# A change to a kernel

A Trainium2 kernel in Tile. Each change is traced through the code before it is run; then its result is given, and at the end why.

## The inputs

From the reference program:

~~~python
D_MODEL = 1024
BATCH = 1
SEQ = 512
DEPTH = 2
CHUNK = 64
N_META = 16
N_HEADS_A = 8
HEAD_DIM = 64
D_A = N_HEADS_A * HEAD_DIM
N_IDX_HEADS = 8
IDX_DIM = HEAD_DIM
TOPK_MAX = 256
POOL_WINDOWS = (2, 4, 8, 16)
N_POOL_GROUPS = len(POOL_WINDOWS)
D_B = D_MODEL // 2
POOL_GROUP_DIM = D_B // N_POOL_GROUPS
Q_BLOCK = 128
ROPE_THETA = 10000.0
EPS = 1e-6
NEG_INF = -1e30
IN_WIDTHS = (D_A, HEAD_DIM, HEAD_DIM, D_A, D_B, D_B, N_IDX_HEADS * IDX_DIM, IDX_DIM, N_IDX_HEADS, 2 * D_MODEL)
D_IN = sum(IN_WIDTHS)
kernel_name = 'hybrid_dsa_pool_gated_block'
_drawn_inputs = setup_inputs
def setup_inputs(seed: int = 0) -> dict:
    key = jax.random.key(seed)
    ks = jax.random.split(key, 12)
    def nrm(k, shape, scale):
        return scale * jax.random.normal(k, shape, jnp.float32)
    return {
        'x': nrm(ks[0], (BATCH, SEQ, D_MODEL), 1.0),
        'meta_tokens': nrm(ks[1], (N_META, D_MODEL), 1.0),
        'norm_gain': 1.0 + nrm(ks[2], (DEPTH, D_MODEL), 0.05),
        'w_in': nrm(ks[3], (DEPTH, D_MODEL, D_IN), D_MODEL ** -0.5),
        'q_norm_gain': 1.0 + nrm(ks[4], (DEPTH, HEAD_DIM), 0.05),
        'k_norm_gain': 1.0 + nrm(ks[5], (DEPTH, HEAD_DIM), 0.05),
        'pool_w': nrm(ks[6], (DEPTH, N_POOL_GROUPS, POOL_GROUP_DIM, POOL_GROUP_DIM), POOL_GROUP_DIM ** -0.5),
        'pool_b': nrm(ks[7], (DEPTH, D_B), 0.02),
        'pool_scale': 1.0 + nrm(ks[8], (DEPTH, D_B), 0.1),
        'w_branch_a': nrm(ks[9], (DEPTH, D_A, D_MODEL), D_A ** -0.5),
        'w_branch_b': nrm(ks[10], (DEPTH, D_B, D_MODEL), D_B ** -0.5),
        'w_out': nrm(ks[11], (DEPTH, D_MODEL, D_MODEL), D_MODEL ** -0.5),
    }
def setup_inputs(seed=0):
    import zlib
    import numpy as np
    out = dict(_drawn_inputs(seed))
    spreads = {}
    factors = {'q_norm_gain': 8.0, 'k_norm_gain': 8.0, 'pool_b': 6.016}
    for name, (base, spread) in spreads.items():
        noise = np.random.default_rng([zlib.crc32(name.encode()), seed]).standard_normal(out[name].shape)
        drawn = base * np.exp(spread * noise) if base else spread * noise
        out[name] = jnp.asarray(drawn.astype(out[name].dtype))
    for name, factor in factors.items():
        out[name] = (out[name] * factor).astype(out[name].dtype)
    return out
~~~

## The kernel

This version passes the check below. Parts that the changes do not touch are left out, as marked.

~~~python
from collections import deque
from contextlib import ExitStack
import concourse.bass as bass
import concourse.tile as tile
from concourse import mybir
from concourse._compat import with_exitstack
F32 = mybir.dt.float32
F32R = mybir.dt.float32r
AF = mybir.ActivationFunctionType
OP = mybir.AluOpType
AX = mybir.AxisListType
def mark(label):
    pass
D = 1024
KT = D // 128
T = 528
NM = 16
NH = 8
HD = 64
EPS = 1e-6
BIG = 1e30
TAKEN = -3e38
IDX_SCALE = (NH ** -0.5) * (HD ** -0.5)
TOK = [(0, 16), (16, 128), (144, 128), (272, 128), (400, 128)]
# ... lines 25 to 45 stand in the diff
    def bank(tag, dt=F32):
        return psum.tile([128, 512], dt, tag=tag, name=tag, bufs=BANKS[tag])
    def w_rows(w, c0, cols):
        return w.rearrange("(k p) e -> p k e", p=128)[:, :, c0:c0 + cols]
    chunks = []
    for l in range(2):
        wi = w_rows(w_in[l], 0, w_in.shape[2])
        chunks.append([(wi[:, :, 512:640], 0), (wi[:, :, 2688:2816], 128)])
# ... lines 54 to 60 left out
    raws, ready = {}, {}
    def w_load():
# ... lines 63 to 66 left out
        kt = chunks[c][0][0].shape[1]
        cols = 2048 // kt
        raws[c] = []
        for s in range(2):
            r = wpool.tile([128, kt // 2, cols], F32, tag="raw", name="raw", bufs=3)
            for src, o in chunks[c]:
                nc.sync.dma_start(r[:, :, o:o + src.shape[2]], src[:, s * kt // 2:(s + 1) * kt // 2, :])
            raws[c].append(r)
    prep_q = deque()
    def w_prep_enqueue():
        c = W["prep"]
        if c >= len(chunks):
            return
        W["prep"] += 1
        kt = chunks[c][0][0].shape[1]
        cols = 2048 // kt
# ... lines 83 to 98 stand in the diff
    def chunk():
        flush_prep()
        c = W["use"]
        W["use"] += 1
        w = ready.pop(c)
        w_prep_enqueue()
        return w
    pend = deque()
    fill = deque()
    count = [0]
    rate = [1]
    def later(fn, n=2):
        pend.append((count[0] + n, fn))
    def pump(n=1):
        for _ in range(n):
            while fill:
                try:
                    next(fill[0])
                    break
# ... lines 118 to 144 stand in the diff
    def drain():
        while fill:
            pump()
    warm = one.tile([128, 1], F32, name="warm")
    ones = one.tile([128, 1], F32, name="ones")
    dve.memset(ones, 1.0)
    act.activation(warm, ones, AF.Exp)
# ... lines 152 to 154 left out
    xt = one.tile([128, 4, D], F32, tag="C", name="xt")
# ... lines 156 to 172 left out
    ctab = consts[:, 328:648].rearrange("p (t d) -> p t d", t=5)
    stab = consts[:, 648:968].rearrange("p (t d) -> p t d", t=5)
# ... lines 175 to 178 left out
    parT = one.tile([128, 32], F32, name="parT")
    psc = one.tile([128, 8], F32, name="psc")
    res = one.tile([128, KT, T], F32, name="res")
# ... lines 182 to 185 left out
    wab = one.tile([128, 4, NH], F32, name="wab")
    wsg = one.tile([128, 4, NH], F32, name="wsg")
    Cq = one.tile([128, 5, 64], F32, name="Cq")
    Sq = one.tile([128, 5, 64], F32, name="Sq")
# ... lines 190 to 192 left out
    def small(n, name):
        return tmp.tile([128, n], F32, tag=f"sm{n}", name=name, bufs=6)
    def tables(l):
        gk = tmp.tile([128, 64], F32, tag="gk", name="gk", bufs=1)
        gp.tensor_scalar(gk, gains[:, 1, l], -0.125, None, op0=OP.mult)
        gq = gains[:, 0, l]
        def bc(g):
            return g[:, None, :].to_broadcast([128, 5, 64])
        def sw(g):
            return g.rearrange("p (a d) -> p a d", a=2)[:, None, ::-1, :].to_broadcast([128, 5, 2, 32])
        s4 = stab.rearrange("p t (a d) -> p t a d", a=2)
        for tab, g, w in ((Ck, gk, Sk), (Cq, gq, Sq)):
            gp.tensor_tensor(tab, ctab, bc(g), op=OP.mult)
            gp.tensor_tensor(w.rearrange("p t (a d) -> p t a d", a=2), s4, sw(g), op=OP.mult)
    def inv_rms(o, i, n):
        gp.tensor_scalar(o, i, 1.0 / n, EPS, op0=OP.mult, op1=OP.add)
        gp.tensor_tensor(o, o, mhalf[:o.shape[0], :1].to_broadcast(list(o.shape)), op=OP.pow)
    HT = {}
    def norm_half(l, hf, rstd):
        a, n = (0, HB) if hf == 0 else (HB, T - HB)
        rb = bank("a")
        for t in ((0, 1, 2) if hf == 0 else (3, 4)):
            s, m = TOK[t]
            pe.transpose(rb[:, s - a:s - a + m], rstd[:m, t:t + 1].to_broadcast([m, 128]), ident[:m, :m])
# ... lines 217 to 228 stand in the diff
        o = s - hf * HB
        hi, lo = HT[hf]
        ps = bank("d")
        for k in range(KT):
            for j, (h, ww) in enumerate(((hi, w[0]), (hi, w[1]), (lo, w[0]))):
                pe.matmul(ps[:m, :256], h[:, k, o:o + m], ww[:, k, :], start=k == 0 and j == 0,
                          stop=k == KT - 1 and j == 2)
        return ps
    def dense(w, mt_, hf, o, n, rhs, kt=KT):
        ps = bank("d")
        hi, lo = rhs
        wh, wl = w
        for k in range(kt):
            lh, ll = wh[:, k, mt_ * 128:(mt_ + 1) * 128], wl[:, k, mt_ * 128:(mt_ + 1) * 128]
            for j, (a, b) in enumerate(((lh, hi), (lh, lo), (ll, hi))):
                pe.matmul(ps[:, :n], a, b[:, k, o:o + n], start=k == 0 and j == 0, stop=k == kt - 1 and j == 2)
        return ps
    def swapped(ap, h):
        return ap.rearrange("p (h a d) -> p h a d", h=h, a=2)[:, :, ::-1, :]
    def kv_post(l, t, ps):
        s, m = TOK[t]
        p2 = ps[:m, :256].rearrange("p (g c) -> p g c", g=2)[:, :, 0:64]
        sq = tmp.tile([128, 64], F32, tag="tt", name="sq", bufs=6)
        ss = small(1, "ss")
        act.activation(sq[:m], ps[:m, 0:64], AF.Square, accum_out=ss[:m])
        rk = small(1, "rk")
        inv_rms(rk[:m], ss[:m], HD)
        t1 = tmp.tile([128, HB], F32, tag="tt", name="t1", bufs=6)
        t2 = tmp.tile([128, HB], F32, tag="tt", name="t2", bufs=6)
        v1 = t1[:m, :128].rearrange("p (g d) -> p g d", g=2)
        for g, (C, S) in enumerate(((Ck, Sk), (ctab, stab))):
            dve.tensor_tensor(v1[:, g], p2[:, g], C[:m, t], op=OP.mult)
            dve.tensor_tensor(t2[:m, 64 * g:64 * g + 64].rearrange("p (a d) -> p a d", a=2),
                              p2[:, g].rearrange("p (a d) -> p a d", a=2)[:, ::-1, :],
                              S[:m, t].rearrange("p (a d) -> p a d", a=2), op=OP.mult)
        if t:
            act.activation(V[:, t - 1, :], ps[:, 64:128], AF.Copy, scale=0.5)
            act.activation(wab[:, t - 1], ps[:, 192:200], AF.Abs, scale=IDX_SCALE)
            act.activation(wsg[:, t - 1], ps[:, 192:200], AF.Sign)
        else:
            act.activation(VM, ps[:m, 64:128], AF.Copy, scale=0.5)
            def meta_values():
                rp = bank("a")
                pe.matmul(rp[:, :64], repl, VM, start=True, stop=True)
# ... lines 273 to 285 stand in the diff
                pe.transpose(tp[:, j * 128:j * 128 + m], ks[:m, j, :], identr[:m, :m])
# ... lines 287 to 299 stand in the diff
            ss = small(4, "ss4")
# ... lines 301 to 324 stand in the diff
        for hh in range(4):
            h = 4 * g + hh
            r = tmp.tile([128, 544], F32, tag="L", name="r", bufs=LB)
            for o, w in KPARTS[i]:
                ps = bank("a")
                pe.matmul(ps[:, :w], qS[:, hh, :], KI[0][:, 0, o:o + w], start=True, stop=False)
# ... lines 331 to 355 stand in the diff
            dve.tensor_scalar(SC[i], SC[i], TAKEN, BIG, op0=OP.not_equal, op1=OP.mult)
            if i == 0:
                dve.memset(SC[0][0:64, n - 64:n], BIG)
        yield
    QS = {}
    SIL = {}
    split_q = []
    def attention(ensure):
# ... lines 364 to 390 stand in the diff
                dve.tensor_scalar(pms[i][:, 2 * j + hh, :], L[hh][:, 0:16], rs[:, hh:hh + 1], None, op0=OP.mult)
            st[u] = L
        def turn(u):
            i = u // 4
            L = st[u]
            pts = []
            for b0 in range(1, i + 2, 2):
                bs = [b for b in (b0, b0 + 1) if b <= i + 1]
                tp = bank("a")
                for x_, b in enumerate(bs):
                    for p in range(2):
                        c = (2 * x_ + p) * 128
                        pe.transpose(tp[:, c:c + 128], L[p][:, TOK[b][0]:TOK[b][0] + 128], ident)
                pt = tmp.tile([128, 4, 128], F32, tag="P", name="pt", bufs=3)
                act.copy(pt[:, :2 * len(bs)], tp[:, :256 * len(bs)].rearrange("p (a c) -> p a c", c=128))
                pts.append((bs, pt))
            st[u] = pts
        def values(u):
            i, j = divmod(u, 4)
            if j == 0:
                pvs[i] = bank("v")
            for bs, pt in st.pop(u):
                for x_, b in enumerate(bs):
                    for p in range(2):
                        pe.matmul(pvs[i][64 * p:64 * p + 64, j * 128:(j + 1) * 128], V[:, b - 1, :],
                                  pt[:, 2 * x_ + p, :], start=j == 0 and b == 1, stop=False, skip_group_check=True)
        def meta_turn(i):
            tp = bank("a")
            pe.transpose(tp[:, :128], pms[i].rearrange("p h c -> p (h c)"), ident)
            pt = tmp.tile([128, 128], F32, tag="ptm", name="ptm", bufs=1)
            act.copy(pt, tp[:, :128])
            pms[i] = pt
        def meta_values(i):
# ... lines 424 to 441 stand in the diff
                    meta_turn(u // 4)
            yield
    def meta_attn(qm):
        ps = bank("a")
# ... lines 446 to 451 stand in the diff
        act.activation(lt[:, :16], ps[:, :16], AF.Exp, scale=-1.0, bias=mn, accum_out=sm)
        yield
        rs = small(1, "mrs")
        dve.reciprocal(rs, sm)
        dve.tensor_scalar(lt[:, :16], lt[:, :16], rs, None, op0=OP.mult)
        yield
# ... lines 458 to 468 stand in the diff
        yield
    ss0 = one.tile([128, 5], F32, name="ss0")
    rstd = one.tile([128, 5], F32, name="rstd0")
    dve.memset(ss0, 1.0)
    junk = one.tile([128, D], F32, tag="Ahi", name="junk")
    junk2 = one.tile([128, D], F32, tag="D", name="junk2")
    def x_half(hf):
        a, n = (0, HB) if hf == 0 else (HB, T - HB)
        ts_ = (0, 1, 2) if hf == 0 else (3, 4)
        for t in ts_:
            s, m = TOK[t]
            src = mt if t == 0 else xt[:, t - 1, :]
            if t:
                act.activation(junk[:m], src, AF.Square, accum_out=ss0[:m, t:t + 1])
            else:
                dve.scalar_tensor_tensor(junk2[:m], src, 1.0, src, op0=OP.mult, op1=OP.mult,
                                         accum_out=ss0[:m, t:t + 1])
        c = slice(0, 3) if hf == 0 else slice(3, 5)
        inv_rms(rstd[:, c], ss0[:, c], D)
        for k in range(KT):
            tp = bank("d" if k % 2 else "a")
            for t in ts_:
                s, m = TOK[t]
                src = mt if t == 0 else xt[:, t - 1, :]
                pe.transpose(tp[:, s - a:s - a + m], src[:, k * 128:(k + 1) * 128], ident[:m, :m])
            (act.copy if k % 2 else dve.tensor_copy)(res[:, k, a:a + n], tp[:, :n])
    mark("start")
    tp = bank("a")
    pe.transpose(tp[:, :32], par, ident[:32, :32])
    dve.tensor_copy(parT, tp[:, :32])
    dve.tensor_scalar(psc, parT[:, 24:32], 0.5, None, op0=OP.mult)
    w_prep_enqueue()
    x_half(0)
    flush_prep()
    norm_half(0, 0, rstd)
    def second_half():
        x_half(1)
        tables(0)
        norm_half(0, 1, rstd)
    hooks = {2: second_half}
    for l in range(2):
        full = [(0, 0, HB, 0), (1, HB, T - HB, 0)]
        halves = full if l == 0 else [(0, 16, HB - 16, 16), (1, HB, T - HB, 0)]
        mark(f"{l}kv")
        wk = chunk()
        flush_prep()
# ... lines 515 to 535 stand in the diff
        mark(f"{l}qidx")
        w = chunk()
        for t in range(1, 5):
            index_queries(t, 1, w)
            group_done()
        if l == 0:
            qm = one.tile([128, NH, 16], F32R, name="qm")
        def queries(g):
            mark(f"{l}q")
            w = chunk()
            for t in range(0 if l == 0 else 1, 5):
                if t == 0:
# ... lines 548 to 554 stand in the diff
        for c in range(2):
            w = chunk()
            for mi in range(2):
                j = 2 * c + mi
                for hf, a, n, o in halves:
# ... lines 560 to 587 stand in the diff
                j = 2 * c + mi
                u = tmp.tile([128, 544], F32, tag="L", name="u", bufs=LB)
                gp.memset(u[:, 0:16], 0.0)
                for hf, a, n, o in full:
# ... lines 592 to 610 stand in the diff
        SIL["a"] = sa
        for c in range(2):
            w = chunk()
            for mi in range(2):
                j = 2 * c + mi
                for hf, a, n, o in halves:
# ... lines 617 to 623 stand in the diff
            tables(1)
        mark(f"{l}mergeb")
        zb = one.tile([128, KT, T], F32, tag="C", name="zb")
        ta = {}
        def merge(w, j0, dst):
            for mi in range(2):
                j = j0 + mi
                if dst is None:
                    ta[j] = tmp.tile([128, T], F32, tag="B", name="ta", bufs=9)
                for hf, a, n, o in halves:
                    ps = dense(w, mi, hf, o, n, HT[hf])
                    act.activation(ta[j][:, a:a + n] if dst is None else dst[:, j, a:a + n], ps[:, :n], AF.Tanh,
                                   scale=0.5)
# ... lines 637 to 664 stand in the diff
        for c in range(2):
            w = chunk()
            for mi in range(4):
                j = 4 * c + mi
# ... lines 669 to 675 stand in the diff
        alo = one.tile([128, 4, T], F32R, tag="Alo", name="alo")
        def splits():
# ... lines 678 to 690 stand in the diff
            nn = HB if hf == 0 else T - HB
            Z[hf] = (one.tile([128, KT, nn], F32R, tag=f"h{hf}hi", name=f"z{hf}hi"),
                     one.tile([128, KT, nn], F32R, tag=f"h{hf}lo", name=f"z{hf}lo"))
        for c in range(2):
            w = chunk()
            for mi in range(4):
                j = 4 * c + mi
                for hf, a, n, o in halves:
                    ps = dense(w, mi, hf, a, n, (ahi, alo), kt=4)
                    d = ta[j][:, a:a + n]
                    dve.scalar_tensor_tensor(d, d, 1.0, ps[:, :n], op0=OP.add, op1=OP.mult)
                    dve.tensor_add(d, d, zb[:, j, a:a + n])
                    act.copy(Z[hf][0][:, j, o:o + n], d)
                    gp.tensor_sub(Z[hf][1][:, j, o:o + n], d, f(Z[hf][0][:, j, o:o + n]))
# ... lines 705 to 707 left out
        if l == 0:
            sq = tmp.tile([128, 544], F32, tag="L", name="sqs", bufs=LB)
# ... lines 710 to 712 left out
            def out_group(w, mi, j, halves):
                for hf, a, n, o in halves:
                    ps = dense(w, mi, hf, o, n, Z[hf])
                    d = res[:, j, a:a + n]
                    dve.scalar_tensor_tensor(d, ps[:, :n], 0.5, d, op0=OP.mult, op1=OP.add)
                    if j == 0:
                        act.activation(sq[:, a:a + n], d, AF.Square)
                    else:
                        t = tmp.tile([128, HB], F32, tag="tt", name="tq", bufs=6)
                        act.activation(t[:, :n], d, AF.Square)
                        gp.tensor_tensor(sq[:, a:a + n], sq[:, a:a + n], t[:, :n], op=OP.add)
# ... lines 724 to 728 left out
                    pe.matmul(sp[:m, t:t + 1], sq[:, s:s + m], ones, start=True, stop=True)
                    dve.tensor_copy(mm[:m, t:t + 1], sp[:m, t:t + 1])
                c = slice(0, 3) if hf == 0 else slice(3, 5)
                inv_rms(rstd[:, c], mm[:, c], D)
            for c in range(2):
                w = chunk()
                for mi in range(2):
                    out_group(w, mi, 2 * c + mi, halves)
            w2 = chunk()
            flush_prep()
            w3 = chunk()
            for hs in (halves[:1], halves[1:]):
                for c, w in ((2, w2), (3, w3)):
                    for mi in range(2):
                        out_group(w, mi, 2 * c + mi, hs)
                if hs[0][0] == 0:
                    later(lambda: stats(0), 1)
                    later(lambda: norm_half(1, 0, rstd), 2)
            hooks = {1: lambda: stats(1), 2: lambda: norm_half(1, 1, rstd)}
        else:
            for c in range(4):
                w = chunk()
                for t in range(1, 5):
                    s, m = TOK[t]
                    hf = 0 if t <= 2 else 1
                    o = s - hf * HB
                    tp = bank("a")
                    for b in range(2):
                        pe.transpose(tp[:, b * 128:(b + 1) * 128], res[:, 2 * c + b, s:s + 128], ident)
                    rt = tmp.tile([128, HB], F32, tag="tt", name="rt", bufs=6)
                    act.copy(rt[:, :256], tp[:, :256])
                    hi, lo = Z[hf]
                    ps = bank("d")
                    for k in range(KT):
                        for jj, (h, ww) in enumerate(((hi, w[0]), (hi, w[1]), (lo, w[0]))):
                            pe.matmul(ps[:, :256], h[:, k, o:o + m], ww[:, k, :], start=k == 0 and jj == 0,
                                      stop=k == KT - 1 and jj == 2)
                    ot = tmp.tile([128, HB], F32, tag="tt", name="ot", bufs=6)
                    dve.scalar_tensor_tensor(ot[:, :256], ps[:, :256], 0.5, rt[:, :256], op0=OP.mult, op1=OP.add)
# ... lines 768 to 770 left out
_OUT = (1, 512, 1024)
# ... lines 772 to 794 left out
def kernel(**inputs):
# ... lines 796 to 804 left out
    for name, a in given:
        arrays[f"in_{name}_dram"] = a
        args.append(nc.dram_tensor(f"in_{name}_dram", a.shape, mybir.dt.from_np(a.dtype), kind="ExternalInput").ap())
    args.append(nc.dram_tensor("out_0_dram", _OUT, F32, kind="ExternalOutput").ap())
# ... lines 809 to 812 left out
~~~

## The check

Each version is built for the chip and then run in the instruction-level simulator with its race detector on. The run must end, and the outputs must be finite and agree with the reference within bounds. A version can fail by a data race, a semaphore race, a deadlock, NaN or inf, wrong values, a read of memory that it has not written, or a refusal by the build. The simulator fills memory that was never written with NaN and refuses most reads of bytes that still belong to an earlier tile. Tile gives a tile its slot at its first write; tiles of one tag take their slots in the order in which the code first writes them, while other ready work may be reordered; a deadlock over slots is found when the kernel is built.

## Change 1, to the kernel above

~~~diff
--- before.py
+++ after.py
@@ -25,21 +25,46 @@
 HB = 272
 NCOL = 968
 LB = 6
-LAG = 2
-R_TOPK = 1.25
-S_TOPK = 2
-R_ATT = 1.05
+R_ATT = 1.15
+FULL = 0.95
 NK = [144, 272, 400, 528]
 KPARTS = [[(0, 272)], [(0, 272)], [(0, 400)], [(0, 272), (272, 256)]]
+class Metered:
+    def __init__(self, engine, cost):
+        self.engine, self.cost, self.us = engine, cost, 0.0
+    def __getattr__(self, name):
+        fn = getattr(self.engine, name)
+        def call(*a, **k):
+            self.us += self.cost(name, *a)
+            return fn(*a, **k)
+        return call
+def cols(ap):
+    n = 1
+    for d in ap.shape[1:]:
+        n *= d
+    return n
+def pe_cost(name, out, a, b):
+    if name == "transpose":
+        return 0.056 if a.dtype == F32R else 0.107
+    n = cols(b)
+    if a.dtype == F32R:
+        return (n if n >= 256 else 4 * n) / 2400
+    return 4 * n / 2400 / (2 if out.shape[0] <= 64 else 1)
+def dve_cost(name, out, a=None, *rest):
+    if name == "memset":
+        return 0.1
+    n = max(cols(out), cols(a))
+    return 0.1 + n * (0.00052 if name in ("tensor_copy", "tensor_scalar") else 0.00104)
 @with_exitstack
 def tile_block(ctx: ExitStack, tc: tile.TileContext, x, meta, w_in, pool_w, w_a, w_b, w_out, rows, hgain, c_tab, out):
     nc = tc.nc
-    pe, act, dve, gp = nc.tensor, nc.scalar, nc.vector, nc.gpsimd
+    act, gp = nc.scalar, nc.gpsimd
+    pe, dve = Metered(nc.tensor, pe_cost), Metered(nc.vector, dve_cost)
     one = ctx.enter_context(tc.tile_pool(name="one", bufs=1))
     wpool = ctx.enter_context(tc.tile_pool(name="wpool", bufs=2))
     tmp = ctx.enter_context(tc.tile_pool(name="tmp", bufs=2))
     psum = ctx.enter_context(tc.tile_pool(name="psum", bufs=4, space=bass.MemoryType.PSUM))
-    ctx.enter_context(tc.manual_schedule(engines={mybir.EngineType.PE}))
+    ctx.enter_context(tc.manual_schedule(engines={mybir.EngineType.PE, mybir.EngineType.DVE}))
     def f(ap):
         return ap.bitcast(F32)
     BANKS = {"d": 3, "a": 4, "v": 1}
@@ -83,16 +108,19 @@
         hi = wpool.tile([128, kt, cols], F32R, tag="whi", name="whi")
         lo = wpool.tile([128, kt, cols], F32R, tag="wlo", name="wlo")
         ready[c] = (hi, lo)
-        def step(s):
-            r = raws[c][s]
+        def high(s):
             a, b = s * kt // 2, (s + 1) * kt // 2
-            act.copy(hi[:, a:b], r)
-            dve.tensor_sub(lo[:, a:b], r, f(hi[:, a:b]))
+            act.copy(hi[:, a:b], raws[c][s])
+        def low(s):
+            a, b = s * kt // 2, (s + 1) * kt // 2
+            dve.tensor_sub(lo[:, a:b], raws[c][s], f(hi[:, a:b]))
             if s == 1:
                 del raws[c]
                 w_load()
-        prep_q.append(lambda: step(0))
-        prep_q.append(lambda: step(1))
+        def second():
+            low(0)
+            high(1)
+        prep_q.extend((lambda: high(0), second, lambda: low(1)))
     def flush_prep():
         while prep_q:
             prep_q.popleft()()
@@ -118,27 +146,32 @@
                 except StopIteration:
                     fill.popleft()
     credit = [0.0]
-    anchors = deque()
-    def last_dve():
-        for ins in reversed(nc.cur_bb.bb.instructions):
-            if ins.engine == mybir.EngineType.DVE:
-                return ins
+    sel = deque()
+    spare, seen = [0.0], [0.0, 0.0]
     def group_done():
         count[0] += 1
-        anchors.append(last_dve())
-        if len(anchors) > LAG + 1:
-            anchors.popleft()
-        if prep_q:
-            prep_q.popleft()()
         due = [p for p in pend if p[0] <= count[0]]
         for p in due:
             pend.remove(p)
         for p in due:
             p[1]()
+        if prep_q:
+            prep_q.popleft()()
         credit[0] += rate[0]
         n = int(credit[0])
         credit[0] -= n
         pump(n)
+        spare[0] += FULL * (pe.us - seen[0]) - (dve.us - seen[1])
+        spare[0] = min(spare[0], 3.0)
+        seen[0], seen[1] = pe.us, dve.us
+        while spare[0] > 0 and sel:
+            before = dve.us
+            try:
+                next(sel[0])
+            except StopIteration:
+                sel.popleft()
+            spare[0] -= dve.us - before
+        seen[1] = dve.us
     def flush():
         while pend:
             pend.popleft()[1]()
@@ -217,12 +250,16 @@
         hi = one.tile([128, KT, n], F32R, tag=f"h{hf}hi", name=f"h{hf}hi")
         lo = one.tile([128, KT, n], F32R, tag=f"h{hf}lo", name=f"h{hf}lo")
         HT[hf] = (hi, lo)
-        for k in range(KT):
-            t = tmp.tile([128, HB], F32, tag="tt", name="t", bufs=6)
-            dve.scalar_tensor_tensor(t[:, :n], res[:, k, a:a + n], parT[:, l * 8 + k:l * 8 + k + 1], rb[:, :n],
-                                     op0=OP.mult, op1=OP.mult)
-            act.copy(hi[:, k], t[:, :n])
-            (gp if k % 2 else dve).tensor_sub(lo[:, k], t[:, :n], f(hi[:, k]))
+        ts_ = {}
+        for k in range(KT + 1):
+            if k < KT:
+                t = ts_[k] = tmp.tile([128, HB], F32, tag="tt", name="t", bufs=6)
+                dve.scalar_tensor_tensor(t[:, :n], res[:, k, a:a + n], parT[:, l * 8 + k:l * 8 + k + 1], rb[:, :n],
+                                         op0=OP.mult, op1=OP.mult)
+                act.copy(hi[:, k], t[:, :n])
+            if k:
+                t = ts_.pop(k - 1)
+                (dve if k % 2 else gp).tensor_sub(lo[:, k - 1], t[:, :n], f(hi[:, k - 1]))
     def tok_group(t, w):
         s, m = TOK[t]
         hf = 0 if t <= 2 else 1
@@ -273,13 +310,15 @@
                 for h in range(NH):
                     dve.tensor_scalar(BV[:, h // 2, h % 2, :], rp[:, :64], hmask[:, h:h + 1], None, op0=OP.mult)
             later(meta_values, 3)
-        dve.tensor_add(t1[:m, :128], t1[:m, :128], t2[:m, :128])
-        dve.tensor_scalar(t1[:m, :64], t1[:m, :64], rk[:m], None, op0=OP.mult)
+        gp.tensor_tensor(t1[:m, :128], t1[:m, :128], t2[:m, :128], op=OP.add)
         ks = tmp.tile([128, 4, 128], F32R, tag="P", name="ks", bufs=3)
         k4 = ks[:m].rearrange("p (g a) (b d) -> p g a b d", g=2, b=2)
         b1 = v1[:, :, None, :].to_broadcast([m, 2, 2, 64])
-        act.copy(k4[:, :, 0], b1)
-        dve.tensor_sub(k4[:, :, 1], b1, f(k4[:, :, 0]))
+        def second():
+            dve.tensor_scalar(t1[:m, :64], t1[:m, :64], rk[:m], None, op0=OP.mult)
+            act.copy(k4[:, :, 0], b1)
+        def third():
+            dve.tensor_sub(k4[:, :, 1], b1, f(k4[:, :, 0]))
         def trans():
             tp = bank("a", F32R)
             for j in range(4):
@@ -287,13 +326,19 @@
             t4 = f(tp).rearrange("p (g j c) -> p g j c", g=2, j=2)
             act.copy(KK[:, :, s:s + m], t4[:, 0, :, :m])
             act.copy(KI[0][:, :, s:s + m], t4[:, 1, :, :m])
-        later(trans, 4)
+        later(second, 1)
+        later(third, 2)
+        later(trans, 3)
     def q_post(t, ps, normed, dst):
         s, m = TOK[t]
         p3 = ps[:m, :256].rearrange("p (h d) -> p h d", h=4)
         t1 = tmp.tile([128, HB], F32, tag="tt", name="t1", bufs=6)
         t2 = tmp.tile([128, HB], F32, tag="tt", name="t2", bufs=6)
         v1 = t1[:m, :256].rearrange("p (h d) -> p h d", h=4)
+        C, S = (Cq[:m, t], Sq[:m, t]) if normed else (ctab[:m, t], stab[:m, t])
+        dve.tensor_tensor(v1, p3, C[:, None, :].to_broadcast([m, 4, 64]), op=OP.mult)
+        dve.tensor_tensor(t2[:m, :256].rearrange("p (h a d) -> p h a d", h=4, a=2), swapped(ps[:m, :256], 4),
+                          S.rearrange("p (a d) -> p a d", a=2)[:, None, :, :].to_broadcast([m, 4, 2, 32]), op=OP.mult)
         if normed:
             sq = tmp.tile([128, HB], F32, tag="tt", name="sq", bufs=6)
             act.activation(sq[:m, :256], ps[:m, :256], AF.Square)
@@ -301,24 +346,22 @@
             dve.tensor_reduce(ss[:m], sq[:m, :256].rearrange("p (h d) -> p h d", h=4), axis=AX.X, op=OP.add)
             rq = small(4, "rq")
             inv_rms(rq[:m], ss[:m], HD)
-            C, S = Cq[:m, t], Sq[:m, t]
-        else:
-            C, S = ctab[:m, t], stab[:m, t]
-        dve.tensor_tensor(v1, p3, C[:, None, :].to_broadcast([m, 4, 64]), op=OP.mult)
-        dve.tensor_tensor(t2[:m, :256].rearrange("p (h a d) -> p h a d", h=4, a=2), swapped(ps[:m, :256], 4),
-                          S.rearrange("p (a d) -> p a d", a=2)[:, None, :, :].to_broadcast([m, 4, 2, 32]), op=OP.mult)
         gp.tensor_tensor(t1[:m, :256], t1[:m, :256], t2[:m, :256], op=OP.add)
-        if normed:
-            dve.tensor_tensor(v1, v1, rq[:m, :, None].to_broadcast([m, 4, 64]), op=OP.mult)
         qs = tmp.tile([128, 4, 128], F32R, tag="P", name="qs", bufs=3)
-        act.copy(qs[:m, :, 0:64], v1)
-        dve.tensor_sub(qs[:m, :, 64:128], v1, f(qs[:m, :, 0:64]))
+        def second():
+            if normed:
+                dve.tensor_tensor(v1, v1, rq[:m, :, None].to_broadcast([m, 4, 64]), op=OP.mult)
+            act.copy(qs[:m, :, 0:64], v1)
+        def third():
+            dve.tensor_sub(qs[:m, :, 64:128], v1, f(qs[:m, :, 0:64]))
         def trans():
             tp = bank("a", F32R)
             for h in range(4):
                 pe.transpose(tp[:, h * 128:h * 128 + m], qs[:m, h, :], identr[:m, :m])
             act.copy(dst, f(tp).rearrange("p (h c) -> p h c", h=4)[:, :, :m])
-        later(trans, 4)
+        later(second, 1)
+        later(third, 2)
+        later(trans, 3)
     SC = {}
     def index_steps(i, g, qS):
         n = NK[i]
@@ -331,25 +374,28 @@
                 pe.matmul(ps[:, :w], qS[:, hh, :], KI[0][:, 1, o:o + w], start=False, stop=True)
                 e = min(w, n - o)
                 act.activation(r[:, o:o + e], ps[:, :e], AF.Relu, scale=wab[:, i, h:h + 1])
-            if h == 0:
-                SC[i] = tmp.tile([128, n], F32, tag=f"sc{i}", name=f"sc{i}", bufs=1)
-                dve.tensor_scalar(SC[i], r[:, :n], wsg[:, i, 0:1], 0.0, op0=OP.mult, op1=OP.add)
-            else:
-                dve.scalar_tensor_tensor(SC[i], r[:, :n], wsg[:, i, h:h + 1], SC[i], op0=OP.mult, op1=OP.add)
+            later(lambda h=h, r=r: accumulate(i, h, r), 1)
             yield
-        if g == 1:
+    def accumulate(i, h, r):
+        n = NK[i]
+        if h == 0:
+            SC[i] = tmp.tile([128, n], F32, tag=f"sc{i}", name=f"sc{i}", bufs=1)
+            dve.tensor_scalar(SC[i], r[:, :n], wsg[:, i, 0:1], 0.0, op0=OP.mult, op1=OP.add)
+        else:
+            dve.scalar_tensor_tensor(SC[i], r[:, :n], wsg[:, i, h:h + 1], SC[i], op0=OP.mult, op1=OP.add)
+        if h == NH - 1:
             dve.memset(SC[i][0:64, n - 64:n], -BIG)
+            if i % 2:
+                sel.append(topk_steps([i - 1, i]))
     def topk_steps(tiles):
         for rnd in range(16):
             m8 = {}
             for i in tiles:
                 m8[i] = small(8, "m8")
-                with tc.issue_after(anchors[0]):
-                    dve.max(m8[i], SC[i])
+                dve.max(m8[i], SC[i])
             yield
             for i in tiles:
-                with tc.issue_after(anchors[0]):
-                    dve.match_replace(SC[i], m8[i], SC[i], TAKEN)
+                dve.match_replace(SC[i], m8[i], SC[i], TAKEN)
             yield
         for i in tiles:
             n = NK[i]
@@ -364,27 +410,39 @@
         st, pvs, pms = {}, {}, {}
         def logits(u):
             i, j = divmod(u, 4)
-            n = NK[i]
-            mn, sm, rs = small(2, "mn"), small(2, "sm"), small(2, "rs")
             if j == 0:
                 ensure(i)
                 pms[i] = tmp.tile([128, NH, 16], F32, tag="pm", name="pm")
-            L = []
+            st[u] = []
             for hh in range(2):
                 h = 2 * j + hh
                 qS = QS[i, h // 4][:, h % 4, :]
-                lt = tmp.tile([128, 544], F32, tag="L", name="lt", bufs=LB)
-                L.append(lt)
                 for pi, (o, w) in enumerate(KPARTS[i]):
                     ps = bank("a")
                     pe.matmul(ps[:, :w], qS, KK[:, 0, o:o + w], start=True, stop=False)
                     pe.matmul(ps[:, :w], qS, KK[:, 1, o:o + w], start=False, stop=True)
-                    e = min(w, n - o)
-                    dve.tensor_tensor_reduce(lt[:, o:o + e], ps[:, :e], SC[i][:, o:o + e], 1.0,
-                                             3e38 if pi == 0 else mn[:, hh:hh + 1], op0=OP.add, op1=OP.min,
-                                             accum_out=mn[:, hh:hh + 1])
-                act.activation(lt[:, :n], lt[:, :n], AF.Exp, scale=-1.0, bias=mn[:, hh:hh + 1],
+                    st[u].append((hh, pi, o, w, ps))
+        def soft(u):
+            i, j = divmod(u, 4)
+            n = NK[i]
+            mn, sm = small(2, "mn"), small(2, "sm")
+            L = {}
+            for hh, pi, o, w, ps in st[u]:
+                if pi == 0:
+                    L[hh] = tmp.tile([128, 544], F32, tag="L", name="lt", bufs=LB)
+                e = min(w, n - o)
+                dve.tensor_tensor_reduce(L[hh][:, o:o + e], ps[:, :e], SC[i][:, o:o + e], 1.0,
+                                         3e38 if pi == 0 else mn[:, hh:hh + 1], op0=OP.add, op1=OP.min,
+                                         accum_out=mn[:, hh:hh + 1])
+            for hh in range(2):
+                act.activation(L[hh][:, :n], L[hh][:, :n], AF.Exp, scale=-1.0, bias=mn[:, hh:hh + 1],
                                accum_out=sm[:, hh:hh + 1])
+            st[u] = L, sm
+        def scale(u):
+            i, j = divmod(u, 4)
+            n = NK[i]
+            L, sm = st[u]
+            rs = small(2, "rs")
             dve.reciprocal(rs, sm)
             for hh in range(2):
                 act.activation(L[hh][:, 16:n], L[hh][:, 16:n], AF.Copy, scale=rs[:, hh:hh + 1])
@@ -424,18 +482,25 @@
             for j in range(4):
                 pe.matmul(pvs[i][:, j * 128:(j + 1) * 128], BV[:, j].rearrange("p a d -> p (a d)"), pms[i],
                           start=False, stop=True, skip_group_check=True)
+        def gated(i):
             s = TOK[i + 1][0]
             dst = SIL["a"][:, :, s:s + 128]
             dve.tensor_tensor(dst, pvs[i].rearrange("p (a c) -> p a c", a=4), dst, op=OP.mult)
             split_q.append((s, 128))
-        for u in range(-2, 17):
-            if u + 2 < 16:
-                logits(u + 2)
+        for u in range(-1, 17):
+            if u + 1 < 16:
+                logits(u + 1)
+            if 0 <= u < 16:
+                scale(u)
             if u >= 1:
                 values(u - 1)
                 if u % 4 == 0:
                     meta_values(u // 4 - 1)
             yield
+            if u + 1 < 16:
+                soft(u + 1)
+            if u >= 1 and u % 4 == 0:
+                gated(u // 4 - 1)
             if 0 <= u < 16:
                 turn(u)
                 if u % 4 == 3:
@@ -446,6 +511,7 @@
         q = qm.rearrange("p h c -> p (h c)")
         pe.matmul(ps[:, :16], q, KK[:, 0, 0:16], start=True, stop=False)
         pe.matmul(ps[:, :16], q, KK[:, 1, 0:16], start=False, stop=True)
+        yield
         mn, sm = small(1, "mmn"), small(1, "msm")
         lt = tmp.tile([128, 544], F32, tag="L", name="lt", bufs=LB)
         dve.tensor_reduce(mn, ps[:, :16], axis=AX.X, op=OP.min)
@@ -458,11 +524,12 @@
         tp = bank("a")
         pe.transpose(tp[:16, :128], lt[:, :16], ident)
         pt = tmp.tile([128, 4, 2, 16], F32, tag="P", name="pt", bufs=3)
-        dve.tensor_copy(pt[:16], tp[:16, :128].rearrange("p (a b c) -> p a b c", a=4, b=2))
+        act.copy(pt[:16], tp[:16, :128].rearrange("p (a b c) -> p a b c", a=4, b=2))
         yield
         pv = bank("v")
         for p in range(2):
             pe.matmul(pv[64 * p:64 * p + 64, :64], VM, pt[:16, :, p, :], start=True, stop=True)
+        yield
         dst = SIL["a"][:, :, 0:16]
         dve.tensor_tensor(dst, pv[:, :64].rearrange("p (a c) -> p a c", a=4), dst, op=OP.mult)
         split_q.append((0, 16))
@@ -515,21 +582,18 @@
         w = chunk()
         KI[0] = one.tile([128, 2, T], F32R, tag="C", name="KI")
         rate[0] = 3
-        held = []
         def index_queries(t, g, w):
             qi = tmp.tile([128, 4, 128], F32R, tag="B", name="qi", bufs=9)
-            q_post(t, tok_group(t, w), False, qi)
-            later(lambda: fill.append(index_steps(t - 1, g, qi)), 5)
+            ps = tok_group(t, w)
+            later(lambda: q_post(t, ps, False, qi), 1)
+            later(lambda: fill.append(index_steps(t - 1, g, qi)), 6)
         for e, (what, t) in enumerate((("k", 0), ("k", 1), ("k", 2), ("q", 1), ("q", 2), ("k", 3), ("k", 4),
                                        ("q", 3), ("q", 4))):
             if e in hooks:
                 hooks[e]()
             if what == "k":
-                held.append((t, tok_group(t, wk)))
-                if l or t >= 2:
-                    for tt, ps in held:
-                        kv_post(l, tt, ps)
-                    held.clear()
+                ps = tok_group(t, wk)
+                later(lambda t=t, ps=ps: kv_post(l, t, ps), 2 - t if l == 0 and t < 2 else 1)
             else:
                 index_queries(t, 0, w)
             group_done()
@@ -548,7 +612,8 @@
                     dst = qm[:, 4 * g:4 * g + 4, :]
                 else:
                     dst = QS[t - 1, g] = tmp.tile([128, 4, 128], F32R, tag="B", name="qq", bufs=9)
-                q_post(t, tok_group(t, w), True, dst)
+                ps = tok_group(t, w)
+                later(lambda t=t, ps=ps, dst=dst: q_post(t, ps, True, dst), 1)
                 group_done()
         mark(f"{l}gate_b")
         sb = one.tile([128, 4, T], F32, tag="D", name="silb")
@@ -560,28 +625,37 @@
                     ps = dense(w, mi, hf, o, n, HT[hf])
                     th = tmp.tile([128, HB], F32, tag="tt", name="th", bufs=6)
                     act.activation(th[:, :n], ps[:, :n], AF.Tanh, scale=0.5)
-                    dve.scalar_tensor_tensor(sb[:, j, a:a + n], th[:, :n], 1.0, ps[:, :n], op0=OP.add, op1=OP.mult)
+                    later(lambda th=th, ps=ps, j=j, a=a, n=n: dve.scalar_tensor_tensor(
+                        sb[:, j, a:a + n], th[:, :n], 1.0, ps[:, :n], op0=OP.add, op1=OP.mult), 1)
                     group_done()
         mark(f"{l}u_b")
         pw = one.tile([128, 4, 128], F32, tag="pw", name="pw")
         nc.sync.dma_start(pw, pool_w[l].rearrange("g c d -> c g d"))
         mhi = one.tile([128, 4, T], F32R, tag="Ahi", name="mhi")
         mlo = one.tile([128, 4, T], F32R, tag="Alo", name="mlo")
+        def finish(j, u, cur):
+            dve.scalar_tensor_tensor(cur[:, 16:544], cur[:, 16:544], 1.0 / (2 << j), u[:, 16:544], op0=OP.mult,
+                                     op1=OP.subtract)
         def mix(j, u, pj, l=l, pw=pw, sb=sb, mhi=mhi, mlo=mlo, halves=halves):
+            b = parT[:, 16 + 4 * l + j:17 + 4 * l + j]
+            s = psc[:, 4 * l + j:4 * l + j + 1]
+            pss = []
             for hf, a, n, o in halves:
                 ps = bank("a")
                 pe.matmul(ps[:, :n], pw[:, j, :], pj[:, 16 + a:16 + a + n], start=True, stop=True)
-                b = parT[:, 16 + 4 * l + j:17 + 4 * l + j]
-                s = psc[:, 4 * l + j:4 * l + j + 1]
-                d = sb[:, j, a:a + n]
-                dve.scalar_tensor_tensor(d, ps[:, :n], b, d, op0=OP.add, op1=OP.mult)
-                act.activation(mhi[:, j, a:a + n], d, AF.Copy, scale=s)
-                dve.scalar_tensor_tensor(mlo[:, j, a:a + n], d, s, f(mhi[:, j, a:a + n]), op0=OP.mult,
-                                         op1=OP.subtract)
+                pss.append(ps)
+            def second():
+                for (hf, a, n, o), ps in zip(halves, pss):
+                    d = sb[:, j, a:a + n]
+                    dve.scalar_tensor_tensor(d, ps[:, :n], b, d, op0=OP.add, op1=OP.mult)
+                    act.activation(mhi[:, j, a:a + n], d, AF.Copy, scale=s)
+            def third():
+                for hf, a, n, o in halves:
+                    dve.scalar_tensor_tensor(mlo[:, j, a:a + n], sb[:, j, a:a + n], s, f(mhi[:, j, a:a + n]),
+                                             op0=OP.mult, op1=OP.subtract)
+            later(second, 1)
+            later(third, 2)
         drain()
-        rate[0] = R_TOPK
-        fill.append(topk_steps([0, 1]))
-        fill.append(topk_steps([2, 3]))
         for c in (1, 0):
             w = chunk()
             for mi in (1, 0):
@@ -592,19 +666,17 @@
                     ps = dense(w, mi, hf, o, n, HT[hf])
                     act.copy(u[:, 16 + a:16 + a + n], ps[:, :n])
                     group_done()
-                cur, spare = u, None
+                cur, other = u, None
                 for e in range(j + 1):
                     d = 1 << e
                     lo_ = 2 * d - 1
-                    nxt = spare if spare is not None else tmp.tile([128, 544], F32, tag="L", name="us", bufs=LB)
+                    nxt = other if other is not None else tmp.tile([128, 544], F32, tag="L", name="us", bufs=LB)
                     gp.tensor_tensor(nxt[:, lo_:544], cur[:, lo_:544], cur[:, lo_ - d:544 - d], op=OP.add)
-                    spare = cur if cur is not u else None
+                    other = cur if cur is not u else None
                     cur = nxt
-                wnd = float(2 << j)
                 gp.tensor_tensor(cur[:, 16:32], cur[:, 16:32], rect[:, j, :], op=OP.mult)
-                dve.scalar_tensor_tensor(cur[:, 16:544], cur[:, 16:544], 1.0 / wnd, u[:, 16:544], op0=OP.mult,
-                                         op1=OP.subtract)
-                later(lambda j=j, u=u, cur=cur: mix(j, u, cur), 4)
+                later(lambda j=j, u=u, cur=cur: finish(j, u, cur), 2 + j // 2)
+                later(lambda j=j, u=u, cur=cur: mix(j, u, cur), 3 + j // 2)
         queries(0)
         mark(f"{l}gate_a")
         sa = one.tile([128, 4, T], F32, tag="D", name="sila")
@@ -617,7 +689,8 @@
                     ps = dense(w, mi, hf, o, n, HT[hf])
                     th = tmp.tile([128, HB], F32, tag="tt", name="th", bufs=6)
                     act.activation(th[:, :n], ps[:, :n], AF.Tanh, scale=0.5)
-                    dve.scalar_tensor_tensor(sa[:, j, a:a + n], th[:, :n], 1.0, ps[:, :n], op0=OP.add, op1=OP.mult)
+                    later(lambda th=th, ps=ps, j=j, a=a, n=n: dve.scalar_tensor_tensor(
+                        sa[:, j, a:a + n], th[:, :n], 1.0, ps[:, :n], op0=OP.add, op1=OP.mult), 1)
                     group_done()
         queries(1)
         if l == 0:
@@ -637,28 +710,17 @@
                     group_done()
         w = chunk()
         merge(w, 0, zb)
-        sel = list(fill)
-        fill.clear()
-        def both():
-            def select(n):
-                while n and sel:
+        def attend():
+            if l == 0:
+                yield from meta_attn(qm)
+            def ensure(i):
+                while len(sel) > (1 if i < 2 else 0):
                     try:
                         next(sel[0])
-                        n -= 1
                     except StopIteration:
-                        sel.pop(0)
-            if l == 0:
-                yield from meta_attn(qm)
-            part = 0.0
-            def ensure(i):
-                while len(sel) > (1 if i < 2 else 0):
-                    select(1)
-            for _ in attention(ensure):
-                part += S_TOPK
-                select(int(part))
-                part -= int(part)
-                yield
-        fill.append(both())
+                        sel.popleft()
+            yield from attention(ensure)
+        fill.append(attend())
         rate[0] = R_ATT
         for c in range(1, 4):
             merge(chunk(), 2 * c, zb)
@@ -669,7 +731,8 @@
                 for hf, a, n, o in halves:
                     ps = dense(w, mi, hf, a, n, (mhi, mlo), kt=4)
                     d = zb[:, j, a:a + n]
-                    dve.scalar_tensor_tensor(d, d, 1.0, ps[:, :n], op0=OP.add, op1=OP.mult)
+                    later(lambda d=d, ps=ps, n=n: dve.scalar_tensor_tensor(d, d, 1.0, ps[:, :n], op0=OP.add,
+                                                                           op1=OP.mult), 1)
                     if hf:
                         group_done()
         ahi = one.tile([128, 4, T], F32R, tag="Ahi", name="ahi")
@@ -678,13 +741,14 @@
             while split_q:
                 a, n = split_q.pop(0)
                 act.copy(ahi[:, :, a:a + n], sa[:, :, a:a + n])
-                dve.tensor_sub(alo[:, :, a:a + n], sa[:, :, a:a + n], f(ahi[:, :, a:a + n]))
+                later(lambda a=a, n=n: dve.tensor_sub(alo[:, :, a:a + n], sa[:, :, a:a + n], f(ahi[:, :, a:a + n])), 1)
         mark(f"{l}mergea")
         for c in range(4):
             merge(chunk(), 2 * c, None)
             splits()
         drain()
         splits()
+        flush()
         mark(f"{l}y_a")
         Z = {}
         for hf, a, n, o in halves:
~~~

### Trace

**Step 1. Inventory, in diff order.**
- Constants and `Metered`: cost counters around `nc.tensor` and `nc.vector`. DVE joins PE in `manual_schedule`.
- `w_prep_enqueue`: split into `high(0)`, `second`, `low(1)`. Touches `whi`, `wlo`, `raw`.
- `group_done`: due callbacks run before `prep_q`, and `sel` is advanced from `spare`.
- `norm_half`: `lo[:, k-1]` is written one trip late (tag `tt`, 6 slots).
- `kv_post`, `q_post`: bodies become the head plus `second` (+1), `third` (+2), `trans` (+3). Tags `tt`, `P`, `sm1`, `sm4`, banks `a`.
- `index_steps` and `accumulate`: the SC update is deferred by one group (tag `L`).
- `topk_steps`: `issue_after` removed.
- `attention`: split into `logits`, `soft`, `scale` and `gated` (banks `a` and `v`, tag `L`).
- `meta_attn`: two more yields, and a copy moved to ACT.
- kv/index loop: `held` is replaced by `later(... kv_post ..., 2 - t if l == 0 and t < 2 else 1)`.
- `queries`, gates, `finish`/`mix`, `attend`, merge and `splits`: consumers deferred through `later`, then `flush()`.

**Step 2. Meaning of `later(fn, 1)`.** `later` stores `count[0] + n`. `group_done` does `count[0] += 1` and then runs every entry with `p[0] <= count[0]`. Something queued with 1 just before a `group_done()` therefore runs inside that same call. Something queued with 1 from within a callback runs at the next group. So `q_post` runs in group N, `second` in N+1, `third` in N+2 and `trans` in N+3. Each tile is written before its next stage, because the callbacks are emitted in that order.

**Step 3. Weight preparation.** The pieces are `high(0)`; `low(0)`, `high(1)`; `low(1)`. `low(1)` deletes `raws[c]` after both halves have been read. `chunk` calls `flush_prep()` before `ready.pop(c)`, so all three pieces are emitted before the matmuls. Closed by that call.

**Step 4. `norm_half`.** At k = 0 only `ts_[0]` and `hi[:, 0]` are written. At k = 4, `ts_[4]` is written and `lo[:, 3]` is formed from `ts_.pop(3)`. At k = 8 only `lo[:, 7]` is formed. At most two `t` tiles are live out of six. `(dve if k % 2 else gp)` now gives lo index 0 to DVE, as the old parity did. All eight planes are written.

**Step 5. Index scores.** Does `drain()` before `u_b` leave accumulates unissued, since it only pumps? For l = 0 there are 9 groups in the kv loop, 4 in `qidx` and 8 in gate_b. Generators are appended at counts 9, 10, 13, 14, 15, 16, 17 and 18, with four steps each and three steps per group. The backlog after group 18 is 6, after 19 it is 3, and after 20 it is 0. Group 21 runs the last accumulates. `drain()` finds nothing, and both selections are already in `sel`.

**Step 6. KI readiness for the first index step.** Step i = 0 at count 9 reads columns 0 to 271, which are tokens of t = 0, 1, 2. The `kv_post` for t = 2 runs at count 3 and its `trans` at count 6. Tile t = 3 has its group at 6 and `trans` at 9, and t = 4 has 7 and 10. Both precede the appends at 13 and 14. KI columns are ready.

**Step 7. When does `kv_post` run in layer 0?** The printed opening calls `w_prep_enqueue()`, `x_half(0)`, `flush_prep()` and `norm_half(0, 0, rstd)`. None of their printed bodies calls `group_done`, so `count[0]` is 0 at e = 0.
- e = 0, `("k", 0)`: `later(..., 2 - 0)` stores target 0 + 2 = 2. `group_done` makes count 1, and nothing is due.
- e = 1, `("k", 1)`: `later(..., 2 - 1)` stores target 1 + 1 = 2. `group_done` makes count 2, and both are due, so `kv_post(0, 0, ps)` and `kv_post(0, 1, ps)` are emitted now.
- e = 2: only here does `if e in hooks: hooks[e]()` run `second_half`.

**Step 8. What do those two calls read?** `kv_post` does, at once and not in a deferred stage:
`for g, (C, S) in enumerate(((Ck, Sk), (ctab, stab)))`
`dve.tensor_tensor(v1[:, g], p2[:, g], C[:m, t], op=OP.mult)`.
With g = 0 this reads `Ck[:16, 0]` for t = 0 and `Ck[:128, 1]` for t = 1, and the following line reads `Sk` likewise.

Who writes them? `tables(l)` does: `for tab, g, w in ((Ck, gk, Sk), (Cq, gq, Sq))` with `gp.tensor_tensor(tab, ctab, bc(g), ...)`. The layer 0 call is `tables(0)`, inside `second_half`, registered as `hooks = {2: second_half}`. The only other printed call is `tables(1)`, much later. The allocation of Ck and Sk is in lines left out, but the printed code shows no other writer.

**Step 9. Did the old code have the same gap?** It kept pairs in `held` and emitted `kv_post` only under `if l or t >= 2`. The first such moment in layer 0 is e = 2, after `hooks[2]()` had emitted `tables(0)`. The removed condition was what ordered the table writes before the reads. The replacement delay lands one group short: target 2 is met at the end of e = 1.

Could scheduling rescue this? Dependencies follow traced order. The read is traced before the write, so the later write can only be ordered after the read. DVE is moreover in manual order, so these reads stay where they are emitted. In layer 1 the tables exist from `tables(1)`, so only layer 0 is hit.

**Step 10. Attention banks, briefly.** For i = 3, `logits` fills 2 heads × 2 parts = 4 banks of tag `a`, all four. `soft` reads them before `turn` asks for another. Before `attend` is queued, the last `q_post` of `queries(1)` runs in group N and its `trans` in N+3. `merge(w, 0, zb)` supplies four groups, so this stage takes no `a` bank inside that gap.

**Step 11. `mix` and `splits`, briefly.** `finish` has delay 2 + j//2 and `mix` 3 + j//2, so the order holds. The `alo` writes deferred from the last `splits()` are emitted by the added `flush()` before the `y_a` matmuls.

**Step 12. Weighing.** Steps 7 to 9 give a read of `Ck` and `Sk` in layer 0 before any printed write, certain on every schedule and very early in the run. NaN could follow from the fill, but the unwritten read comes first. The forecast is a failure by a read of memory never written, with a small doubt over whether the unprinted lines initialise these tables.

Verdict before the run: it reads memory that it has not written, or goes out of bounds (chance of passing: 4 in 100).

### Result

The version deadlocked.

~~~text
DeadlockException: Deadlock detected!
Tile pw_6474 (needed by I-6475, InstDMACopy from kernel.py::633) is waiting for a slot of tag 'pw' (without tag= or offset=, a tile's tag is its name) of pool 'one' (bufs=1); all of that tag's slots are held by pw_1410.
Tile whi_226 (needed by I-254, InstTensorCopy from kernel.py::113) is waiting for a slot of tag 'whi' (without tag= or offset=, a tile's tag is its name) of pool 'wpool' (bufs=2); all of that tag's slots are held by whi_123, whi_216.
Tile raw_224 (needed by I-225, InstDMACopy from kernel.py::98) is waiting for a slot of tag 'raw' (without tag= or offset=, a tile's tag is its name) of pool 'wpool' (bufs=3); all of that tag's slots are held by raw_174, raw_176, raw_222.
Tile a_356 (needed by I-357, InstMatmult from kernel.py::39) is waiting for a slot of tag 'a' (without tag= or offset=, a tile's tag is its name) of pool 'psum' (bufs=4); all of that tag's slots are held by a_318, a_326, a_334, a_342.
If the tiles on a line above must be live at the same time, raise bufs= for their tag or give some of them another tag.
  line 873, in kernel: with tile.TileContext(nc) as tc:
~~~

## Trying a fix

Tile whi_226 belongs to the third weight chunk. The kv loop still uses wk (whi_123) and w (whi_216), so high(0), I-254, must wait for the PE groups of ("k", 4) at e = 6. But group_done emits second at e = 1, and its low(0) is a DVE operation behind I-254. Change 1 put DVE in manual order, so every DVE copy of second_half at e = 2 stands behind low(0). The spacing of a_318, a_326, a_334 and a_342 fits the even k of x_half(1), and a_356 the bank rb of norm_half. The PE stops there and never reaches e = 6. The raw_224 and pw lines are likely consequences. Preparation must wait until the older chunk's last matmuls are emitted; undoing the manual order would drop the change's aim. The w2 and w3 loop has the same slip. Steps 7 to 9 also hold: kv_post must follow tables(0).

~~~diff
--- before.py
+++ after.py
@@ -99,4 +99,5 @@
             raws[c].append(r)
     prep_q = deque()
+    hold = [False]
     def w_prep_enqueue():
         c = W["prep"]
@@ -156,5 +157,5 @@
         for p in due:
             p[1]()
-        if prep_q:
+        if prep_q and not hold[0]:
             prep_q.popleft()()
         credit[0] += rate[0]
@@ -594,5 +595,6 @@
             if what == "k":
                 ps = tok_group(t, wk)
-                later(lambda t=t, ps=ps: kv_post(l, t, ps), 2 - t if l == 0 and t < 2 else 1)
+                hold[0] = t < 4
+                later(lambda t=t, ps=ps: kv_post(l, t, ps), 3 - t if l == 0 and t < 2 else 1)
             else:
                 index_queries(t, 0, w)
@@ -804,4 +806,5 @@
             for hs in (halves[:1], halves[1:]):
                 for c, w in ((2, w2), (3, w3)):
+                    hold[0] = hs[0][0] == 0 or c == 2
                     for mi in range(2):
                         out_group(w, mi, 2 * c + mi, hs)
~~~

Preparation pieces now start at e = 6, after the last matmuls on wk, and the three remaining group_done calls emit all three. In the w2 and w3 loop they wait for the last use of w2. The table reads follow tables(0) at count 3. The new load is three kv_post calls together: three d banks, three ks tiles of tag P and six sm1 tiles, each just fitting. A later slot cycle under manual DVE order remains the main risk, since some lines are left out. Chance of passing: 66 in 100.

The patched version passed the check.

The pass confirms that the patched version builds and that its values hold in the simulator; it was not run on a chip. The patch cures the fault: preparation keeps its pieces and DVE its manual order. It gives up no preparation before e = 6, because `wk` and `w` held both `whi` slots until the last matmuls on `wk`. No run tested the `w2`/`w3` or `kv_post` hunk alone, and the former rests on a guess that left-out lines call `group_done()`.

## Why change 1 failed

An engine in manual order must not be given an instruction whose wait, for its own slot or for a write that itself waits for a slot, ends only through work queued behind it on that engine. The rule comes from `manual_schedule`, which now holds DVE to traced order. In the passing kernel only PE was in manual order, so the `dve.tensor_copy` calls of `x_half(1)` could overtake the waiting subtraction. A table must also be written before its reader is traced, which `if l or t >= 2` ensured.

On a chip. The build stops while the instructions are being ordered, so no program exists and nothing reaches a chip.

The trace in hindsight. Step 3 went wrong. It closed the preparation with `flush_prep()` preceding `ready.pop(c)`, which proves that the data is ready for its own chunk. It assumed that the new `whi` tile could get a slot when written. Step 1 had noted that DVE joined `manual_schedule`, but no step asked what then queues behind `dve.tensor_sub(lo[:, a:b], raws[c][s], f(hi[:, a:b]))`. Counting two slots against `wk`, `w` and the next chunk would have shown it.

Steps 7 to 9 are sound on the code. The patched version lacks that fault, since `3 - t` makes `kv_post` for t = 0 and 1 due at count 3, after `tables(0)`. Its effect in the failing version was not run, and step 12 erred in ranking it first, because the build stopped on the slot cycle.

To carry over. When an engine is moved to manual order, check each of its instructions that touches a tile prefetched into a rotating tag: count the live slots at that point, and see whether the slot's last reader needs anything queued later on the same engine.
